# A change to a kernel

A Trainium2 kernel in raw Bass. Each change is traced through the code before it is run; then its result is given, and at the end why.

## The inputs

From the reference program:

~~~python
D_MODEL = 1024
BATCH = 1
SEQ = 256
DEPTH = 2
N_A = DEPTH // 2
N_B = DEPTH - N_A
PLE_DIM = 256
EPS = 1e-6
NEG = -1e30
BIG = 1e30
RET_HEADS = D_MODEL // 256
RET_QK_DIM = D_MODEL // RET_HEADS
RET_V_DIM = 2 * RET_QK_DIM
RET_QK_W = RET_HEADS * RET_QK_DIM
RET_V_W = RET_HEADS * RET_V_DIM
RET_CHUNK = 128
ROPE_BASE = 10000.0
NSA_DK = 128
NSA_DV = 128
NSA_W = 2 * D_MODEL
NSA_HEADS = NSA_W // NSA_DV
NSA_GROUPS = 4
NSA_HPG = NSA_HEADS // NSA_GROUPS
NSA_KV_W = NSA_GROUPS * NSA_DK
CMP_LEN = 32
CMP_STRIDE = 16
CMP_HIDDEN = 256
SEL_BLOCK = 64
N_SEL = 16
WIN = 512
Q_BLOCK = 128
DEPTH_2 = 1
CHUNK = 128
A_GROUPS = 8
A_GROUP_DIM = D_MODEL // A_GROUPS
A_WIDTH = A_GROUPS * A_GROUP_DIM
B_HEADS = 8
B_QK_DIM = 64
B_V_DIM = 2 * B_QK_DIM
B_QK_WIDTH = B_HEADS * 2 * B_QK_DIM
B_WIDTH = B_HEADS * B_V_DIM
ROPE_THETA = 10000.0
LN_EPS = 1e-5
RMS_EPS = 1e-5
DEEPNORM_ALPHA = (2 * DEPTH_2) ** 0.25
DEEPNORM_BETA = (8 * DEPTH_2) ** -0.25
IN_WIDTH = sum(IN_SIZES)
def setup_inputs(seed=0):
    out = dict(first_inputs(seed))
    for name, value in second_inputs(seed + 1).items():
        if name != "x":
            out[name + "_2"] = value
    return out
def setup_inputs(seed=0):
    import zlib
    import numpy as np
    out = dict(_drawn_inputs(seed))
    spreads = {}
    factors = {'ret_norm': 3.101,
     'ret_gn': 6.519,
     'kv_norm': 8.0,
     'cmp_pe_k': 8.0,
     'cmp_pe_v': 26.574,
     'nsa_norm': 8.0,
     'ple_norm': 24.772,
     'final_norm': 3.001,
     'a_ln_g_2': 8.0,
     'a_ln_b_2': 45.459,
     'a_b_s_2': 8.0,
     'b_lam_q1_2': 3.611,
     'b_lam_k1_2': 8.0,
     'b_lam_q2_2': 64.0,
     'b_lam_k2_2': 64.0,
     'b_subln_g_2': 31.88}
    for name, (base, spread) in spreads.items():
        noise = np.random.default_rng([zlib.crc32(name.encode()), seed]).standard_normal(out[name].shape)
        drawn = base * np.exp(spread * noise) if base else spread * noise
        out[name] = __import__('jax').numpy.asarray(drawn.astype(out[name].dtype))
    for name, factor in factors.items():
        out[name] = (out[name] * factor).astype(out[name].dtype)
    return out
~~~

## The kernel

This version passes the check below. Parts that the changes do not touch are left out, as marked.

~~~python
from contextlib import ExitStack
import numpy as np
import concourse.bass as bass
from concourse import mybir
F32 = mybir.dt.float32
F32R = mybir.dt.float32r
I32 = mybir.dt.int32
ALU = mybir.AluOpType
ACT = mybir.ActivationFunctionType
AX_X = mybir.AxisListType.X
P = 128
D = 1024
T = 256
MT = T // P
KD = D // P
# ... lines 16 to 19 left out
NH, NG, HPG, DK = 16, 4, 4, 128
NSA_W = NH * DK
CMP_LEN, CMP_STRIDE, CMP_HID = 32, 16, 256
# ... lines 23 to 31 left out
BH, BQK, BV = 8, 64, 128
# ... lines 33 to 37 left out
RAW_SLOTS = 3
SPLIT_SLOTS = 4
AHEAD = 3
CH = 2048
MISC = 4
WARM = (4, 3)
HALF = 512
# ... lines 45 to 76 left out
COLUMNS = {"ple0": KD, "kv": KD, "nsa": KD, "ple1": KD, "fin": KD, "ret_gn": RH * RV // P,
           "sub_ln": 1, "pe_k": CMP_LEN, "pe_v": CMP_LEN, "a_bs": AG}
class Plan:
    def __init__(self):
        self.sched = []
        self.chunks = []
# ... lines 83 to 91 left out
    def block(self, name, chunks, orient, xt):
        self.blocks[name] = dict(chunks=chunks, orient=orient, xt=xt)
    def half(self, name, i, part):
        b = self.blocks[name]
        key = b["chunks"][i][0]
        n = len(b["chunks"])
        if part == 0:
            self.chunk_no[key] = len(self.chunks)
            self.chunks.append(b["chunks"][i])
# ... lines 101 to 103 left out
            self.sched.append(("chunk", name, i, first, i == n - 1, 0))
        else:
            self.uses += 1
            self.used_up[self.chunk_no[key]] = self.uses
            self.sched.append(("chunk", name, i, False, i == n - 1, 1))
        self.opened = 1 - part
        self.upto[name] = len(self.chunks)
        self.done_at[name] = self.uses
    def run(self, name, parts=None):
        b = self.blocks[name]
        n = len(b["chunks"])
        for i in (range(n) if parts is None else parts):
            key = b["chunks"][i][0]
            if key not in self.chunk_no:
                self.chunk_no[key] = len(self.chunks)
                self.chunks.append(b["chunks"][i])
            last_use = b["chunks"][i][6]
            self.uses += 1
            if last_use:
                self.used_up[self.chunk_no[key]] = self.uses
            first = name not in self.block_no
            if first:
                self.block_no[name] = len(self.block_no)
            self.sched.append(("chunk", name, i, first, i == n - 1))
        self.upto[name] = len(self.chunks)
        self.done_at[name] = self.uses
    def slots(self, lent_from, lent_to):
        self.slot, self.slot_before = [], []
        last_in = [None] * SPLIT_SLOTS
        for c in range(len(self.chunks)):
            n = SPLIT_SLOTS - 1 if lent_from <= c < lent_to else SPLIT_SLOTS
            i = min(range(n), key=lambda j: -1 if last_in[j] is None else last_in[j])
# ... lines 136 to 141 stand in the diff
            n += 1
        return n
    def misc(self, *name):
        self.misc_no[name] = len(self.misc_no)
        self.sched.append(("misc", name))
        self.upto[name] = len(self.chunks) - self.opened
FIRST_CUTS = (0, 1, 2, 4, 6, 8)
def weight_blocks(plan, w):
    def std(name, src, col, ktiles, orient, xt, kper=4, cuts=None):
        cuts = cuts or range(0, ktiles + 1, kper)
        ch = []
        for c, (k0, k1) in enumerate(zip(cuts, cuts[1:])):
            rows = src[k0 * P:k1 * P, col:col + HALF]
            ch.append(((name, c), rows.rearrange("(k p) n -> p k n", p=P), range(k0, k1), HALF, 0, HALF, True))
        plan.block(name, ch, orient, xt)
# ... lines 157 to 163 stand in the diff
        std(f"ret_g{h}", rw, 4 * D + h * HALF, KD, "nat", "A")
    for n, src in enumerate([w["ple_w_emb"][0], w["ple_w_emb"][1], w["w_ple_2"][0]]):
        for i in range(2):
            std(f"emb{n}_{i}", src, i * HALF, 2, "nat", "P", kper=2)
    for i in range(2):
        std(f"ple0_{i}", w["ple_w_gate"][0], i * HALF, KD, "nat", "A")
        std(f"ple1_{i}", w["ple_w_gate"][1], i * HALF, KD, "nat", "C")
        std(f"ple2_{i}", w["w_ple_gate_2"][0], i * HALF, KD, "nat", "A")
        std(f"nsa_out{i}", w["nsa_w_out"][0], i * HALF, 16, "nat", "AB")
    for i, part in enumerate(["kc", "vc", "ks", "vs", "kw", "vw"]):
        std(part, w["kv_w"], i * HALF, KD, "nat" if part in ("vs", "vw") else "tr", "B")
    for kv in "kv":
        src = w[f"cmp_w1_{kv}"]
        ch = [((f"cmp_{kv}", c), src[c * 8 * P:(c + 1) * 8 * P, :].rearrange("(k p) n -> p k n", p=P),
               range(c * 8, c * 8 + 8), CMP_HID, 0, CMP_HID, True) for c in range(CMP_LEN // 8)]
        plan.block(f"cmp_{kv}", ch, "cmp", "cmp")
    nw = w["nsa_w_in"][0]
    for g in range(NG):
        std(f"nsa_q{g}", nw, g * HALF, KD, "tr", "C")
        std(f"nsa_g{g}", nw, NSA_W + g * HALF, KD, "tr", "C")
    plan.block("nsa_b", [(("nsa_b", 0), nw[:, 2 * NSA_W:2 * NSA_W + 3 * NH].rearrange("(k p) n -> p k n", p=P),
                          range(KD), 3 * NH, 0, 3 * NH, True)], "gate", "C")
    w2 = w["w_in_2"][0]
    for s, seg in enumerate(["ua", "va", "za", "qh", "kh", "vh", "zb", "ga", "gb"]):
        for i in range(2):
            std(f"{seg}{i}", w2, s * D + i * HALF, KD, "nat", "A")
    for i in range(2):
        std(f"wa{i}", w["w_branch_a_2"][0], i * HALF, KD, "nat", "B")
        std(f"wb{i}", w["w_branch_b_2"][0], i * HALF, KD, "nat", "C")
        std(f"wo{i}", w["w_out_2"][0], i * HALF, KD, "nat", "B")
# ... lines 194 to 197 left out
def tensor_order(plan):
    r, m = plan.run, plan.misc
    def norm(n, pairs=range(4)):
        for j in pairs:
            m("norm", n, j)
    norm("ret")
    for i in range(2):
# ... lines 205 to 207 left out
        r(f"ret_k{i}")
# ... lines 209 to 224 left out
    norm("ple0", (0, 1))
# ... lines 226 to 228 left out
    norm("ple0", (2, 3))
# ... lines 230 to 235 left out
    norm("kv")
    r("kc")
    r("vc")
    r("ks", [0])
    r("cmp_k", [0])
    r("ks", [1])
# ... lines 242 to 283 left out
    norm("ple1", (0, 1))
    plan.half("nsa_out1", 3, 1)
    r("ple1_0", [0])
    norm("ple1", (2, 3))
# ... lines 288 to 291 left out
    norm("fin", (0, 1))
    r("emb2_1")
    r("ple2_0", [0])
    norm("fin", (2, 3))
# ... lines 296 to 322 left out
    for h in range(BH):
        m("D", h, 0)
        m("D", h, 1)
# ... lines 326 to 345 left out
    r("wo0", [0])
    m("mT", 2)
    m("mT", 3)
    r("wo1", [0])
    r("wo0", [1])
    r("wo1", [1])
def xt_order():
    o = [("norm", "ret", j) for j in range(4)] + [("p", 0)]
    for h in range(RH):
        o += [("onT", h, 0), ("onT", h, 1)]
    o += [("norm", "ple0", j) for j in range(4)] + [("p", 1)]
    o += [("norm", "kv", j) for j in range(4)] + [("cmp", "k"), ("norm", "nsa", 0), ("norm", "nsa", 1)]
    o += [("cmp", "v"), ("norm", "nsa", 2), ("norm", "nsa", 3)]
    for g in range(NG):
        o += [("PV", g, 0), ("PV", g, 1)]
    o += [("p", 2)]
    o += [("norm", "ple1", j) for j in range(4)]
    o += [("norm", "fin", j) for j in range(4)]
    o += [(n, j) for n in ("yaT", "obT", "mT") for j in range(4)]
    return {n: i for i, n in enumerate(o)}
# ... lines 366 to 373 stand in the diff
             "nsa_q": "nsa", "nsa_g": "nsa"}
    for k, n in pairs.items():
        if name.startswith(k):
            return ("norm", n, two)
    if name == "nsa_b":
        return ("norm", "nsa", j // 2)
    if name in ("kc", "vc", "ks", "vs", "kw", "vw"):
        return ("norm", "kv", two)
    if name.startswith("ret_out"):
        return ("onT", i, 1)
    if name.startswith("nsa_out"):
        return ("PV", i, 1)
    if name.startswith("emb"):
        return ("p", int(name[3]))
    if name.startswith("cmp"):
        return ("cmp", name[-1])
    if name.startswith("wa"):
        return ("yaT", two)
    if name.startswith("wb"):
        return ("obT", two)
    if name.startswith("wo"):
        return ("mT", two)
    return ("norm", "fin", two)
def build(nc, w, consts, ret_consts, out):
    plan = Plan()
# ... lines 399 to 404 stand in the diff
            return ctx.enter_context(nc.sbuf_tensor(name, shape, dt))
        def sem(name):
            return ctx.enter_context(nc.semaphore(name))
        raw = [sb(f"raw{i}", [P, CH]) for i in range(RAW_SLOTS)]
        whi = [sb(f"whi{i}", [P, CH], F32R) for i in range(SPLIT_SLOTS)]
        wlo = [sb(f"wlo{i}", [P, CH], F32R) for i in range(SPLIT_SLOTS)]
        xhi = {s: sb(f"xhi{s}", [P, KD, T], F32R) for s in "ABC"}
        xlo = {s: sb(f"xlo{s}", [P, KD, T], F32R) for s in "ABC"}
        phi = sb("phi", [P, 2, T], F32R)
        plo = sb("plo", [P, 2, T], F32R)
        keysA_last = sb("keysA_last", [P, KEYS_A], F32R)
        h = sb("h", [P, MT, D])
        const_w = {k: v.shape[1] for k, v in shape_constants().items()}
        const_w.update(COLUMNS)
        trig_w = const_w["cos"] + const_w["sin"]
        head = sb("head", [P, P + KD])
        cbuf = sb("cbuf", [P, sum(const_w[k] for k in CONST_ORDER + list(COLUMNS))])
        cv, at = {"ident": head[:, 0:P], "ret": head[:, P:P + KD]}, 0
        for k in CONST_ORDER + list(COLUMNS):
            cv[k] = cbuf[:, at:at + const_w[k]]
            at += const_w[k]
        ident = cv["ident"]
        gains = sb("gains", [P, 2, D])
        gain = [gains[:, i] for i in range(2)]
        p_in = sb("p_in", [P, PLE // P, T])
        ssq = sb("ssq", [P, MT, 2])
# ... lines 431 to 434 left out
        small = sb("small", [P, 160])
# ... lines 436 to 440 left out
        def carve(name, n, shape=None, start=None):
            a = here[0] if start is None else start
# ... lines 443 to 446 left out
            return ap if shape is None else ap.rearrange(shape[0], **shape[1])
# ... lines 448 to 454 left out
        on = k3("on", 1024, MT)
# ... lines 456 to 460 left out
        rc, at = {}, 0
        for k in RET_CONST_ORDER:
            rc[k] = rbuf[:, at:at + const_w[k]]
            at += const_w[k]
# ... lines 465 to 481 left out
        for i, K in enumerate((P, T)):
            prob.append(carve(f"prob{i}", 4 * 2 * K).rearrange("p (h a k) -> p h a k", h=4, a=2))
            probc.append(carve(f"probc{i}", 4 * 16).rearrange("p (h k) -> p h k", h=4))
        PT = k3("PT", 4 * 512, 4)
        keysA = [[(whi[SPLIT_SLOTS - 1][:, (4 * lo + g) * KEYS_A:(4 * lo + g + 1) * KEYS_A] if 4 * lo + g < 7
                   else keysA_last[:]) for g in range(NG)] for lo in range(2)]
        keysB = [[wlo[SPLIT_SLOTS - 1][:, (4 * lo + g) * 2 * P:(4 * lo + g + 1) * 2 * P] for g in range(NG)]
# ... lines 489 to 493 left out
        nmax = [small[:, 16 + 12 * i:28 + 12 * i] for i in range(2)]
        lsum = [small[:, 40 + 12 * i:52 + 12 * i] for i in range(2)]
        rsc = [small[:, 64 + 12 * i:76 + 12 * i] for i in range(2)]
# ... lines 497 to 503 left out
        embs = [emb, gains, k3("emb2", 2048, MT, start=10240)]
        q2T = k3("q2T", 2048, BH, start=9216)
        k2T = k3("k2T", 2048, BH)
        turn1 = carve("turn1", 512)
        turn2 = carve("turn2", 512)
        gtmp = [carve("gtmp0", 1024, start=8192), carve("gtmp1", 1024, start=regions["turn1"])]
        aT = [carve(f"aT{i}", 384) for i in range(2)]
        qk = [k3(f"qk{i}", 1024, MT, start=1024 * i) for i in range(2)]
        pd = [carve(f"pd{i}", 768, start=768 * i) for i in range(2)]
        ob = carve("ob", 512)
        vh = k3("vh", 2048, MT, start=regions["ua"])
        sz = k3("sz", 2048, MT, start=regions["za"])
        merged = k3("merged", 2048, MT, start=regions["wsT"])
        lamv = k3("lamv", 256, 4, start=regions["turn1"])
        turns = [k3(f"turns{i}", 64, MT) for i in range(4)]
        rot = sb("rot", [P, 2, MT, BQK // 2])
        posi = sb("posi", [P, MT], I32)
        lams = small[:, 88:96]
        sub_gain = small[:, 96:97]
        ms4 = small[:, 100:104]
        rs4 = small[:, 104:108]
        nm = [small[:, 108 + 4 * i:112 + 4 * i] for i in range(2)]
        ls = [small[:, 116 + 4 * i:120 + 4 * i] for i in range(2)]
        rl = [small[:, 124 + 4 * i:128 + 4 * i] for i in range(2)]
        root_fin = small[:, 132:134]
        raw_in = [sem(f"raw_in{i}") for i in range(RAW_SLOTS)]
        hi_done = sem("hi_done")
        lo_done = sem("lo_done")
        chunk_used = sem("chunk_used")
        misc_full = [sem(f"misc_full{i}") for i in range(MISC)]
        operand_hi_done = sem("operand_hi_done")
        operand_ready = sem("operand_ready")
        x_in = [sem(f"x_in{i}") for i in range(MT)]
        const_in = sem("const_in")
        head_in = sem("head_in")
        trig_in = sem("trig_in")
        decay_in = sem("decay_in")
        warm_set = sem("warm_set")
        roots_spread = sem("roots_spread")
        first_tile = sem("first_tile")
        h_final = sem("h_final")
        p_rows_in = sem("p_rows_in")
        gain_in = [sem(f"gain_in{i}") for i in range(2)]
        residual_piece = sem("residual_piece")
        squares_summed = sem("squares_summed")
        root_asked = sem("root_asked")
        root_done = sem("root_done")
        rows_normed = sem("rows_normed")
        ret_rotated = sem("ret_rotated")
        ret_values_ready = sem("ret_values_ready")
# ... lines 554 to 628 left out
        nat_no = {n: i for i, n in enumerate(n for n in plan.block_no if plan.blocks[n]["orient"] == "nat")}
        def tile_wait(eng, name, m):
            if m == 0:
                eng.wait_ge(first_tile, nat_no[name] + 1)
            else:
                block_wait(eng, name)
        block_names, misc_names = list(plan.block_no), list(plan.misc_no)
        freed, roots_done = {}, {}
        def signal(semaphore):
            count = [0]
            def on(ins):
                count[0] += 1
                ins.then_inc(semaphore, 1)
                return semaphore, count[0]
            return on
        NORMS = ["ret", "ple0", "kv", "ple1", "fin"]
        ones = gains[:, 0, 0:P]
        def scores_of(hd, mp, qt):
            at_ = mp * P if qt == 0 else 2 * P + mp * T
            return pd[hd % 2][:, at_:at_ + (qt + 1) * P]
# ... lines 649 to 672 stand in the diff
                sp.wait_ge(out_ready[m], half + 1)
                sp.dma_start(out[0, m * P:m * P + P, half * HALF:half * HALF + HALF],
                             h[:, m, half * HALF:half * HALF + HALF]).then_inc(stored, 16)
            sp.wait_ge(stored, 16 * 2 * MT)
        @block.gpsimd
        def _(pool):
            pows = [0]
            def rsqrt(src, dst, n):
                pool.wait_ge(root_asked, pows[0] + 1)
                nc.gpsimd.tensor_tensor(dst, src, neg_half[:, 0:n], ALU.pow).then_inc(root_done, 1)
                pows[0] += 1
            def load_gain(n):
                src, slot = broadcast[n]
                pool.dma_start(gain[slot], src.to_broadcast([P, D])).then_inc(gain_in[slot], 16)
            def load_p(n):
                if n:
                    pool.wait_ge(operand_ready, xt_no[("p", n - 1)] + 1)
                pool.dma_start(p_in[:], w["p_T"][n]).then_inc(p_rows_in, 16)
            nc.gpsimd.memset(neg_half[:], -0.5).then_inc(power_set, 1)
            pool.wait_ge(power_set, 1)
            for m in range(MT):
                rsqrt(ms[:, m:m + 1], rstd[:, m:m + 1], 1)
            roots_done["ret"] = pows[0]
            load_p(0)
            for hd in range(RH):
                rsqrt(small[:, 0:2], small[:, 2:4], MT)
# ... lines 699 to 708 left out
            for i, kv in enumerate("kv"):
# ... lines 710 to 717 left out
            for i, nm_ in enumerate(["b_lam_q1_2", "b_lam_k1_2", "b_lam_q2_2", "b_lam_k2_2"]):
# ... lines 719 to 733 left out
            pool.wait_ge(va_ready, 2)
            load_gain("ln_g")
            load_gain("ln_b")
            for j in range(BH // 2):
                rsqrt(ms4, rs4, 4)
            for m in range(MT):
                rsqrt(ms[:, m:m + 1], rstd[:, m:m + 1], 1)
                if m == 0:
                    roots_done["out"] = pows[0]
                    pool.wait_ge(gain_in[0], 48)
                pool.wait_ge(scaled, m + 1)
                piece = h[:, 0, m * HALF:m * HALF + HALF]
                nc.gpsimd.tensor_tensor(piece, piece, gain[0][:, m * HALF:m * HALF + HALF], ALU.add)\
                    .then_inc(out_ready[0], 1)
        @block.scalar
        def _(act):
            done = [0]
            xts = [0]
            def split_until(n):
                while done[0] < min(n, len(plan.chunks)):
# ... lines 754 to 764 stand in the diff
                misc_wait(act, *name)
            def before_block(name):
                split_until(plan.ahead(plan.upto[name]))
                block_wait(act, name)
            def hi_of(dst, src):
                nc.scalar.activation(dst, src, ACT.Copy).then_inc(operand_hi_done, 1)
                xts[0] += 1
            ssq_on, ssq_last = signal(squares_summed), []
            def square(m, nb, piece=None):
                if piece is not None:
                    act.wait_ge(residual_piece, piece)
                if ssq_last:
                    act.wait_ge(*ssq_last.pop())
                ssq_last.append(ssq_on(nc.scalar.activation(
                    junk[:, 0:HALF], h[:, m, nb * HALF:nb * HALF + HALF], ACT.Square, scale=float(D) ** -0.5,
                    accum_out=ssq[:, m, nb:nb + 1])))
            def squares(first, nb):
# ... lines 782 to 792 stand in the diff
                                               ACT.Copy, scale=cv[g][:, k:k + 1])
                ins.then_inc(operand_hi_done, 1)
                xts[0] += 1
            def p_hi(n):
                act.wait_ge(p_rows_in, 16 * (n + 1))
                if n:
                    block_wait(act, f"emb{n - 1}_1")
                hi_of(phi[:], p_in[:])
# ... lines 801 to 806 stand in the diff
                act.wait_ge(x_in[m], 16)
                for nb in range(2):
                    square(m, nb)
                split_until(len(FIRST_CUTS) + m)
            def y_hi(hd):
                act.wait_ge(const_in, 16)
                for j in range(2):
                    misc_wait(act, "onT", hd, j)
                    for f in range(2):
                        k = 4 * hd + 2 * j + f
                        ins = nc.scalar.activation(xhi["BC"[k // KD]][:, k % KD], bank("onT", hd, j)[:, f * T:f * T + T],
                                                   ACT.Copy, scale=cv["ret_gn"][:, k:k + 1])
                    ins.then_inc(operand_hi_done, 1)
                    xts[0] += 1
            split_until(plan.ahead(plan.upto["ret_k1"]))
            act.wait_ge(root_done, roots_done["ret"])
            p_hi(0)
            for hd in range(RH):
                before_block(f"ret_v{hd}")
                if hd >= 2:
                    misc_wait(act, "o", hd - 2, 1)
                for m in range(MT):
                    ins = nc.scalar.activation(ret_v[hd % 2][:, m], pair(f"ret_v{hd}")[m][:], ACT.Copy,
# ... lines 830 to 841 left out
            def emb_copy(n, i):
                before_block(f"emb{n}_{i}")
                for m in range(MT):
                    ins = nc.scalar.activation(embs[n][:, m, i * HALF:i * HALF + HALF],
                                               pair(f"emb{n}_{i}")[m][:], ACT.Copy)
                freed[f"emb{n}_{i}"] = emb_on(ins)
            def ple_gate(n):
                act.wait_ge(root_done, roots_done[("ple0", "ple1", "fin")[n]])
                roots = (rstd, rstd, root_fin)[n]
                for i in range(2):
                    name = f"ple{n}_{i}"
# ... lines 853 to 859 left out
            split_until(plan.ahead(plan.upto[("norm", "ple0", 0)]))
            squares(0, 0)
            norm_hi("ple0", "A", (0, 1))
# ... lines 863 to 866 left out
            norm_hi("ple0", "A", (2, 3))
            p_hi(1)
            ple_gate(0)
            def copy_block(name, dsts, on):
                before_block(name)
                for m in range(2):
                    src = pair(name)[m][:]
                    if len(dsts[m].shape) == 3:
                        src = src.rearrange("p (a t) -> p a t", a=dsts[m].shape[1])
                    ins = nc.scalar.activation(dsts[m], src, ACT.Copy)
                freed[name] = on(ins)
            def sparse_attention():
# ... lines 879 to 882 left out
                def hidden(kv):
                    before_block("cmp_" + kv)
                    act.wait_ge(hid_zero, 1)
                    for r in (0, SECOND):
                        ins = nc.scalar.activation(hid[r:r + NBLK], pair("cmp_" + kv)[0][r:r + NBLK, 0:CMP_HID],
                                                   ACT.Copy)
# ... lines 889 to 900 left out
                def cmp_hi(i):
                    b = blk[i].rearrange("p (l c) -> p l c", c=NBLK)
                    for half in range(2):
                        ins = nc.scalar.activation(cmp_x(half)[:, :, 0:NBLK], b[:, 16 * half:16 * half + 16], ACT.Copy)
                    ins.then_inc(operand_hi_done, 1)
                    xts[0] += 1
                def queries(g):
                    name = f"nsa_q{g}"
                    before_block(name)
                    for b in range(2):
                        ins = nc.scalar.activation(q_hi[:, 2 * b:2 * b + 2],
                                                   pair(name)[b][:].rearrange("p (a t) -> p a t", a=2), ACT.Copy)
                    q_on(ins)
                def keys(name, at_):
                    before_block(name)
                    for b in range(2):
                        src = pair(name)[b][:].rearrange("p (a t) -> p a t", a=2)
                        for a in range(2):
                            nc.scalar.activation(keysA[0][2 * b + a][:, at_:at_ + P], src[:, a, 0:P], ACT.Copy)
                            ins = nc.scalar.activation(keysB[0][2 * b + a][:, at_:at_ + P], src[:, a, P:T], ACT.Copy)
# ... lines 921 to 930 left out
                keys("ks", 0)
# ... lines 932 to 940 left out
                for g in range(NG):
                    ins = nc.scalar.activation(keysA[0][g][:, 2 * P:KEYS_A],
                                               bank("kcmp")[:, g * NCMP:g * NCMP + KCMP], ACT.Copy)
# ... lines 944 to 952 left out
                nc.scalar.activation(vcmp[0:64], bank("vcmp")[0:64, :], ACT.Copy)
                signal(vcmp_hi_ready)(nc.scalar.activation(PTc[64:96], bank("vcmp")[64:96, :], ACT.Copy))
                def exps(g, qt, hd):
# ... lines 956 to 958 left out
                    for i, src in enumerate([probc[qt][:, hd, 0:NCMP], prob[qt][:, hd, 0, 0:K],
                                             prob[qt][:, hd, 1, 0:K]]):
                        j = 3 * hd + i
                        ins = nc.scalar.activation(src, src, ACT.Exp, bias=nmax[qt][:, j:j + 1], scale=-1.0,
# ... lines 963 to 973 left out
                def probsT(g, qt):
                    for kind in (("s0", "w0", "c"), ("s0", "s1", "w0", "w1", "c"))[qt]:
                        misc_wait(act, "PT", g, qt, kind)
                        if kind == "c":
                            ins = nc.scalar.activation(PTc[0:96], bank("PT", g, qt, kind)[0:96, :], ACT.Copy)
                        else:
                            ins = nc.scalar.activation(PT[:, KINDS[kind]], bank("PT", g, qt, kind), ACT.Copy)
# ... lines 981 to 1005 left out
                split_until(plan.ahead(plan.upto[("norm", "ple1", 0)]))
# ... lines 1007 to 1013 left out
            def second_block():
# ... lines 1015 to 1020 left out
                norm_hi("fin", "A", (0, 1))
                squares(12, 1)
                emb_copy(2, 1)
                norm_hi("fin", "A", (2, 3))
                ple_gate(2)
                def block_to(name, dst, func, on):
                    before_block(name)
                    for m in range(MT):
                        ins = nc.scalar.activation(dst[:, m], pair(name)[m][:], func, scale=root_fin[:, m:m + 1])
# ... lines 1030 to 1051 left out
                def to_heads(which, i):
                    dst = {"qT": q2T, "kT": k2T}[which]
                    for j in range(2):
                        before_misc(which, i, j)
                        k = 4 * i + 2 * j
                        freed[(which, i, j)] = qkT_on(nc.scalar.activation(
                            dst[:, k:k + 2, :], bank(which, i, j)[:].rearrange("p (k t) -> p k t", k=2), ACT.Copy))
                for i in range(2):
                    to_heads("qT", i)
                    block_to(f"vh{i}", half(vh, i), ACT.Copy, vh_on)
# ... lines 1062 to 1072 left out
                def exps(hd):
                    act.wait_ge(diff_scores_ready, 4 * hd + 4)
                    for mp in range(2):
                        for qt in range(2):
                            src = scores_of(hd, mp, qt)
                            j = 2 * mp + qt
                            ins = nc.scalar.activation(src, src, ACT.Exp, bias=nm[hd % 2][:, j:j + 1], scale=-1.0,
                                                       accum_out=ls[hd % 2][:, j:j + 1])
                    dx_on(ins)
                start = [i for i, st in enumerate(plan.sched) if st == ("misc", ("D", 0, 0))][0]
                for st in plan.sched[start:]:
# ... lines 1084 to 1092 left out
                    if kind == "D" and st[1][2] == 1:
                        split_until(plan.ahead(plan.upto[st[1]]))
                        exps(j)
                    elif kind == "aT":
                        before_misc("aT", j)
                        freed[("aT", j)] = aT_on(nc.scalar.activation(aT[j % 2], bank("aT", j)[:, 0:384], ACT.Copy))
                    elif kind == "ob":
                        before_misc("ob", j)
                        ob_on(nc.scalar.activation(ob, bank("ob", j)[:], ACT.Copy))
                    elif kind == "obT":
                        before_misc("obT", j)
                        nc.scalar.activation(xhi["C"][:, 2 * j:2 * j + 2, :],
                                             bank("obT", j).rearrange("p (k t) -> p k t", k=2),
                                             ACT.Copy, scale=sub_gain).then_inc(operand_hi_done, 1)
                        xts[0] += 1
                    elif kind == "mT":
                        before_misc("mT", j)
                        hi_of(xhi["B"][:, 2 * j:2 * j + 2, :], bank("mT", j).rearrange("p (k t) -> p k t", k=2))
                split_until(len(plan.chunks))
                act.wait_ge(centred, 1)
                act.wait_ge(root_done, roots_done["out"])
                for b in range(2):
                    piece = h[:, 0, b * HALF:b * HALF + HALF]
                    nc.scalar.activation(piece, piece, ACT.Copy, scale=rstd[:, 0:1]).then_inc(scaled, 1)
            second_block()
        @block.vector
        def _(dve):
            done = [0]
            xts = [0]
            n_pow = [0]
            step_on, h_on, sT_on, on_on = (signal(dve_step), signal(residual_piece), signal(ret_scores_ready),
                                                 signal(ret_rows_ready))
            xt_on, rope_on, xn_on = signal(operand_ready), signal(ret_rotated), signal(rows_normed)
            def split_until(n):
                while done[0] < min(n, len(plan.chunks)):
                    c = done[0]
# ... lines 1129 to 1135 stand in the diff
            def link(ins):
                reached = step_on(ins)
                dve.wait_ge(*reached)
                return reached
            def before_misc(*name, ahead=AHEAD):
                split_until(plan.ahead(plan.upto[name], ahead))
                misc_wait(dve, *name)
            def before_block(name):
                split_until(plan.ahead(plan.upto[name]))
                block_wait(dve, name)
            def lo_of(name, dst, src, hi):
                assert xt_no[name] == xts[0], name
                xts[0] += 1
                dve.wait_ge(operand_hi_done, xts[0])
                ins = nc.vector.tensor_tensor(dst, src, hi.bitcast(F32), ALU.subtract)
                return xt_on(ins)
            def ask_pow(ins):
                ins.then_inc(root_asked, 1)
                n_pow[0] += 1
                return root_done, n_pow[0]
            def norm_stats(n, m):
                dve.wait_ge(squares_summed, 4 * NORMS.index(n) + (3 + m if n != "ret" else 2 + 2 * m))
                return ask_pow(nc.vector.scalar_tensor_tensor(out=ms[:, m:m + 1], in0=ssq[:, m, 0:1], scalar=EPS,
                                                              in1=ssq[:, m, 1:2], op0=ALU.add, op1=ALU.add))
            def norm_rows(n, m, asked):
# ... lines 1161 to 1171 stand in the diff
                xts[0] += 1
                dve.wait_ge(operand_hi_done, xts[0])
                for k in (2 * j, 2 * j + 1):
                    ins = nc.vector.scalar_tensor_tensor(
                        out=xlo[s][:, k], in0=bank("norm", n, j)[:, (k % 2) * T:(k % 2) * T + T],
                        scalar=cv[g][:, k:k + 1], in1=xhi[s][:, k].bitcast(F32), op0=ALU.mult, op1=ALU.subtract)
                freed[("norm", n, j)] = xt_on(ins)
            def p_lo(n):
                lo_of(("p", n), plo[:], p_in[:], phi[:])
            def residual(names, n, s):
                for i, name in enumerate(names):
                    split_until(plan.ahead(plan.upto[name]))
                    for m in range(MT):
                        tile_wait(dve, name, m)
                        piece = h[:, m, i * HALF:i * HALF + HALF]
                        freed[name] = h_on(nc.vector.tensor_tensor(piece, piece, pair(name)[m][:], ALU.add))
                    if i == 0:
                        norm_lo(n, s, (0, 1))
                for m in range(MT):
                    norm_stats(n, m)
# ... lines 1192 to 1195 left out
            def ple_add(n, norm):
                for i in range(2):
                    split_until(plan.ahead(plan.upto[f"ple{n}_{i}"]))
                    dve.wait_ge(ple_emb_ready, 2 * n + 2 if n < 2 else 6)
                    for m in range(MT):
# ... lines 1201 to 1204 left out
                        if norm:
# ... lines 1206 to 1209 left out
                        if norm == "kv" and i == 1 and m == 0:
                            asked = norm_stats(norm, 0)
                if norm == "kv":
                    finish_norm(norm, asked)
            nc.vector.memset(gains[:, 0, 0:T], 1.0).then_inc(warm_set, 1)
            norm_lo("ret", "A")
            norm_stats("ret", 0)
            asked = norm_stats("ret", 1)
# ... lines 1218 to 1221 left out
            split_until(plan.chunk_no[("ret_k0", 1)] + 1)
# ... lines 1223 to 1228 left out
            for i in range(2):
                for which, dst in (("q", ret_qT), ("k", ret_kT)):
                    name = f"ret_{which}{i}"
                    before_block(name)
                    for j in range(2):
# ... lines 1234 to 1238 left out
                        nc.vector.tensor_tensor(dst[:, k], rope1[:, 0:T], rope2[:, T:2 * T], ALU.subtract)
                        ins = nc.vector.tensor_tensor(dst[:, k + 1], rope1[:, T:2 * T], rope2[:, 0:T], ALU.add)
# ... lines 1241 to 1250 left out
            def group_norm(hd):
# ... lines 1252 to 1255 left out
                asked = ask_pow(nc.vector.tensor_scalar(small[:, 0:2], aggr[:, :, 1], EPS, None, ALU.add))
# ... lines 1257 to 1264 left out
                for m in range(MT):
                    ins = nc.vector.tensor_scalar(on[:, m], on[:, m], small[:, 2 + m:3 + m], None, ALU.mult)
                on_on(ins)
            def gated(hd):
                for j in range(2):
# ... lines 1270 to 1273 left out
                    for f in range(2):
                        k = 4 * hd + 2 * j + f
                        x = "BC"[k // KD]
                        ins = nc.vector.scalar_tensor_tensor(
                            out=xlo[x][:, k % KD], in0=bank("onT", hd, j)[:, f * T:f * T + T],
                            scalar=cv["ret_gn"][:, k:k + 1], in1=xhi[x][:, k % KD].bitcast(F32),
# ... lines 1280 to 1287 left out
            residual(["ret_out0", "ret_out1"], "ple0", "A")
            p_lo(1)
            ple_add(0, "kv")
            def sparse_attention():
# ... lines 1292 to 1304 left out
                def blocks(i, name):
                    before_block(name)
                    pe_rows = cv[("pe_k", "pe_v")[i]]
                    dst = blk[i].rearrange("p (l g n) -> p l g n", l=CMP_LEN, g=NG)
                    for b in range(2):
# ... lines 1310 to 1314 left out
                        ins = nc.vector.tensor_tensor(dst[:, :, 2 * b:2 * b + 2, :], win, add, ALU.add)
                    freed[name] = blk_on(ins)
                key_lo_on = signal(keys_lo_ready)
                def keys_lo(name, at_, n):
                    dve.wait_ge(keys_hi_ready, n)
                    for b in range(2):
                        src = pair(name)[b][:].rearrange("p (a t) -> p a t", a=2)
                        for a in range(2):
                            g = 2 * b + a
                            nc.vector.tensor_tensor(keysA[1][g][:, at_:at_ + P], src[:, a, 0:P],
                                                    keysA[0][g][:, at_:at_ + P].bitcast(F32), ALU.subtract)
                            ins = nc.vector.tensor_tensor(keysB[1][g][:, at_:at_ + P], src[:, a, P:T],
# ... lines 1327 to 1350 left out
                split_until(plan.ahead(plan.upto["ks"]))
                keys_lo("ks", 0, 1)
# ... lines 1353 to 1445 left out
            def second_block():
# ... lines 1447 to 1453 left out
                norm_lo("fin", "A", (0, 1))
                for m in range(MT):
                    asked = norm_stats("fin", m)
                norm_lo("fin", "A", (2, 3))
# ... lines 1458 to 1464 left out
                pos_f = small[:, 130:132]
# ... lines 1466 to 1526 left out
                for i in range(2):
                    for which in range(2):
                        name = ("qh", "kh")[which] + str(i)
                        before_block(name)
                        for m in range(MT):
# ... lines 1532 to 1540 left out
                            dst = qk[which][:, m].rearrange("p (a s b) -> p a s b", s=2, b=BQK // 2)
                            nc.vector.tensor_tensor(dst[:, :, 0], t1[:, :, 0], t2[:, :, 1], ALU.subtract)
                            dve.wait_ge(*qk_on(nc.vector.tensor_tensor(dst[:, :, 1], t1[:, :, 1], t2[:, :, 0],
# ... lines 1544 to 1547 left out
                def scores(hd, mp):
                    before_misc("D", hd, mp)
                    ps = bank("D", hd, mp)
# ... lines 1551 to 1557 left out
                    freed[("D", hd, mp)] = reached
# ... lines 1559 to 1576 left out
                start = [i for i, st in enumerate(plan.sched) if st == ("misc", ("D", 0, 0))][0]
                for st in plan.sched[start:]:
# ... lines 1579 to 1600 left out
                    if kind == "D":
# ... lines 1602 to 1661 left out
        def _(pe):
            def operand(blk, k, m0, m1):
# ... lines 1664 to 1666 left out
                if len(s) == 2:
                    s, k = s[k // KD], k % KD
                return xhi[s][:, k, m0:m1], xlo[s][:, k, m0:m1]
            def chunk(name, i, first, last, part=None):
                blk = plan.blocks[name]
                key, _, ks, width, off, cols, _ = blk["chunks"][i]
# ... lines 1673 to 1676 left out
                pe.wait_ge(lo_done, c + 1)
                n = len(ks) * width
                hi = whi[plan.slot[c]][:, 0:n].rearrange("p (k n) -> p k n", n=width)
                lo = wlo[plan.slot[c]][:, 0:n].rearrange("p (k n) -> p k n", n=width)
                ps = acc[b % 2]
                ins = None
                if blk["orient"] == "nat" and last:
                    for m in range(MT):
# ... lines 1685 to 1687 left out
                        for j, k in enumerate(ks):
# ... lines 1689 to 1693 left out
                            ins = nc.tensor.matmul(o, xl, hi[:, j], start=False, stop=(j == len(ks) - 1))
# ... lines 1695 to 1697 left out
                for j, k in enumerate(ks):
                    if part is not None and j // 2 != part:
# ... lines 1700 to 1703 left out
                    start, stop = first and j == 0, last and j == len(ks) - 1
# ... lines 1705 to 1711 left out
                    elif blk["orient"] == "tr":
# ... lines 1713 to 1733 left out
            def transposes(dst, srcs):
                for i, (s, n) in enumerate(srcs):
                    ins = nc.tensor.transpose(dst[:, i * P:i * P + P], s, ident)
                return ins
            def misc(name):
# ... lines 1739 to 1743 left out
                if kind == "norm":
                    j = name[2]
                    if name[1] == "ret":
                        if j == 0:
                            for m in range(MT):
                                pe.wait_ge(x_in[m], 16)
                                if m == 0:
                                    pe.wait_ge(head_in, 16)
                                for k in range(KD):
                                    to = bank("norm", "ret", k // 2)
# ... lines 1754 to 1758 left out
                    else:
                        if name[1] == "kv":
                            pe.wait_ge(rows_normed, MT)
                            src = xn_kv
                        else:
                            pe.wait_ge(residual_piece, 4 * (NORMS.index(name[1]) - 1) + MT * (1 + j // 2))
                            src = h
                        ins = transposes(ps, [(src[:, m, k * P:k * P + P], P) for k in (2 * j, 2 * j + 1)
# ... lines 1767 to 1866 left out
                elif kind in ("yaT", "mT"):
                    j = name[1]
                    if kind == "yaT":
                        pe.wait_ge(gated_a_ready, j + 1)
                        src = ua
                    else:
                        pe.wait_ge(merged_ready, MT * (1 + j // 2))
                        src = merged
                    ins = transposes(ps, [(src[:, m, k * P:k * P + P], P) for k in (2 * j, 2 * j + 1)
# ... lines 1876 to 1882 left out
                elif kind == "D":
# ... lines 1884 to 1910 left out
            def ones_products(n):
                for _ in range(n):
                    nc.tensor.matmul(acc[1][1][:, 0:T], ones, gains[:, 0, 0:T], start=True, stop=True)
            pe.wait_ge(warm_set, 1)
            ones_products(WARM[0])
            for step in plan.sched:
                if step[0] == "chunk":
                    chunk(*step[1:])
                else:
                    misc(step[1])
                    if step[1] == ("norm", "ret", 3):
# ... lines 1922 to 1926 left out
def kernel(**inputs):
# ... lines 1928 to 1942 left out
    args["head"] = give("head", _np.ascontiguousarray(_np.concatenate(
# ... lines 1944 to 1956 left out
    out = nc.dram_tensor("out_0_dram", (1, T, D), _mybir.dt.float32, kind="ExternalOutput").ap()
# ... lines 1958 to 1960 left out
~~~

## The check

Each version is built for the chip and then run in the instruction-level simulator with its race detector on. The run must end, and the outputs must be finite and agree with the reference within bounds. A version can fail by a data race, a semaphore race, a deadlock, NaN or inf, wrong values, a read of memory that it has not written, or a refusal by the build. The simulator fills memory that was never written with NaN and refuses most reads of bytes that still belong to an earlier tile.

## Change 1, to the kernel above

~~~diff
--- before.py
+++ after.py
@@ -136,6 +136,21 @@
             self.slot.append(i)
             self.slot_before.append(last_in[i])
             last_in[i] = c
+    def raws(self):
+        self.raw, self.raw_before = [], []
+        small = len(FIRST_CUTS) - 1
+        last_in = [None] * RAW_SLOTS
+        at = 0
+        for c, (_, _, ks, width, *_) in enumerate(self.chunks):
+            if c < small:
+                i, at = at // CH, at + len(ks) * width
+                self.raw.append((i, at - len(ks) * width - i * CH, (c, c - 3)[c > 2] + 1))
+                self.raw_before.append(None)
+            else:
+                i = (c - 3) % RAW_SLOTS
+                self.raw.append((i, 0, (c - 3) // RAW_SLOTS + 1 + (2, 1, 0)[i]))
+                self.raw_before.append(last_in[i])
+            last_in[i] = c
     def ahead(self, upto, most=AHEAD):
         n = upto
         while n < min(upto + most, len(self.chunks)) and (self.slot_before[n] is None or self.slot_before[n] < upto - 1):
@@ -157,7 +172,7 @@
     rw = w["ret_w_in"][0]
     for i in range(2):
         std(f"ret_q{i}", rw, i * HALF, KD, "tr", "A", cuts=FIRST_CUTS if i == 0 else None)
-        std(f"ret_k{i}", rw, D + i * HALF, KD, "tr", "A", cuts=(0, 2, 4, 8) if i == 0 else None)
+        std(f"ret_k{i}", rw, D + i * HALF, KD, "tr", "A")
         std(f"ret_out{i}", w["ret_w_out"][0], i * HALF, 16, "nat", "BC")
     for h in range(RH):
         std(f"ret_v{h}", rw, 2 * D + h * HALF, KD, "nat", "A")
@@ -366,8 +381,6 @@
 def xt_needed(name, i, j):
     if name == "ret_q0":
         return ("norm", "ret", (FIRST_CUTS[i] + j) // 2)
-    if name == "ret_k0":
-        return ("norm", "ret", (0, 1, 2)[i] + j // 2)
     half = min(i, 1)
     two = 2 * half + j // 2
     pairs = {"ret_q": "ret", "ret_k": "ret", "ret_v": "ret", "ret_g": "ret", "ple0_": "ple0", "ple1_": "ple1",
@@ -399,6 +412,7 @@
     weight_blocks(plan, w)
     tensor_order(plan)
     plan.slots(plan.chunk_no[("kc", 0)], plan.upto[("T", NG - 1, 1, HPG - 1)] + AHEAD)
+    plan.raws()
     xt_no = xt_order()
     with ExitStack() as ctx:
         def sb(name, shape, dt=F32):
@@ -649,24 +663,25 @@
         block = ctx.enter_context(nc.Block())
         broadcast = {"fin": (w["final_norm"].unsqueeze(0), 0), "a_g": (w["a_ln_g_2"], 1), "a_b": (w["a_ln_b_2"], 0),
                      "ln_g": (w["ln_g_2"], 1), "ln_b": (w["ln_b_2"], 0)}
+        def raw_part(c):
+            i, at, _ = plan.raw[c]
+            return raw[i][:, at:at + len(plan.chunks[c][2]) * plan.chunks[c][3]]
         def cmp_x(half):
             return (xhi, xlo)[half]["A"][:].rearrange("p k t -> p (k t)").rearrange("p (l c) -> p l c", c=P)
         @block.sync
         def _(sp):
             for m in range(MT):
                 sp.dma_start(h[:, m], w["x"][0, m * P:m * P + P]).then_inc(x_in[m], 16)
-                if m == 0:
-                    sp.dma_start(head[:], w["head"]).then_inc(head_in, 16)
             for c, (key, src, ks, width, *_) in enumerate(plan.chunks):
-                if c >= RAW_SLOTS:
-                    sp.wait_ge(lo_done, c - RAW_SLOTS + 1)
+                if plan.raw_before[c] is not None:
+                    sp.wait_ge(lo_done, plan.raw_before[c] + 1)
                 n = len(ks) * width
-                dst = raw[c % RAW_SLOTS][:, 0:n].rearrange("p (k n) -> p k n", n=width)
-                sp.dma_start(dst, src).then_inc(raw_in[c % RAW_SLOTS], 16)
+                sp.dma_start(raw_part(c).rearrange("p (k n) -> p k n", n=width), src).then_inc(raw_in[plan.raw[c][0]], 16)
                 if c == 5:
                     sp.dma_start(rbuf[:, 0:trig_w], ret_consts[:, 0:trig_w]).then_inc(trig_in, 16)
                 if c == 8:
                     sp.dma_start(rbuf[:, trig_w:], ret_consts[:, trig_w:]).then_inc(decay_in, 16)
+                if c == 10:
                     sp.dma_start(cbuf[:], consts).then_inc(const_in, 16)
             for i in range(2 * MT):
                 m, half = divmod(i, 2)
@@ -754,11 +769,10 @@
                     c = done[0]
                     key, _, ks, width, *_ = plan.chunks[c]
                     size = len(ks) * width
-                    act.wait_ge(raw_in[c % RAW_SLOTS], 16 * (c // RAW_SLOTS + 1))
+                    act.wait_ge(raw_in[plan.raw[c][0]], 16 * plan.raw[c][2])
                     if plan.slot_before[c] is not None:
                         act.wait_ge(chunk_used, plan.used_up[plan.slot_before[c]])
-                    nc.scalar.activation(whi[plan.slot[c]][:, 0:size], raw[c % RAW_SLOTS][:, 0:size],
-                                         ACT.Copy).then_inc(hi_done, 1)
+                    nc.scalar.activation(whi[plan.slot[c]][:, 0:size], raw_part(c), ACT.Copy).then_inc(hi_done, 1)
                     done[0] += 1
             def before_misc(*name, ahead=AHEAD):
                 split_until(plan.ahead(plan.upto[name], ahead))
@@ -782,11 +796,13 @@
                 for m in range(MT):
                     square(m, nb, first + nb * MT + m + 1)
             def norm_hi(n, s, pairs=range(4)):
+                if n == "ret":
+                    split_until(1)
                 for j in pairs:
                     before_misc("norm", n, j, ahead=0 if n == "ret" else 1 + j // 2)
                     norm_hi_pair(n, n, s, j)
                     if n == "ret":
-                        split_until(j + 2 if j else 2)
+                        split_until(j + 2)
             def norm_hi_pair(n, g, s, j):
                 for k in (2 * j, 2 * j + 1):
                     ins = nc.scalar.activation(xhi[s][:, k], bank("norm", n, j)[:, (k % 2) * T:(k % 2) * T + T],
@@ -801,6 +817,9 @@
             junk = arena[:, 8704:8704 + HALF]
             v_on, sg_on = signal(ret_values_ready), signal(ret_gate_ready)
             emb_on, sig_on = signal(ple_emb_ready), signal(ple_gate_ready)
+            act.dma_start(head[:], w["head"]).then_inc(head_in, 16)
+            act.wait_ge(warm_set, 1)
+            nc.scalar.activation(ssq[:, 0, 0:1], gains[:, 0, 0:1], ACT.Copy)
             act.wait_ge(head_in, 16)
             norm_hi("ret", "A")
             for m in range(MT):
@@ -1129,7 +1148,7 @@
                     key, _, ks, width, *_ = plan.chunks[c]
                     size = len(ks) * width
                     dve.wait_ge(hi_done, c + 1)
-                    nc.vector.tensor_tensor(wlo[plan.slot[c]][:, 0:size], raw[c % RAW_SLOTS][:, 0:size],
+                    nc.vector.tensor_tensor(wlo[plan.slot[c]][:, 0:size], raw_part(c),
                                             whi[plan.slot[c]][:, 0:size].bitcast(F32),
                                             ALU.subtract).then_inc(lo_done, 1)
                     done[0] += 1
@@ -1161,11 +1180,13 @@
                 dve.wait_ge(*asked)
                 xn_on(nc.vector.tensor_scalar(xn_kv[:, m], h[:, m], rstd[:, m:m + 1], None, ALU.mult))
             def norm_lo(n, s, pairs=range(4)):
+                if n == "ret":
+                    split_until(1)
                 for j in pairs:
                     before_misc("norm", n, j, ahead=0 if n == "ret" else 1 + j // 2)
                     norm_lo_pair(n, n, s, j)
                     if n == "ret":
-                        split_until(j + 2 if j else 2)
+                        split_until(j + 2)
             def norm_lo_pair(n, g, s, j):
                 name = ("norm", g, j)
                 assert xt_no[name] == xts[0], name
~~~

### Trace

1. The diff, hunk by hunk.
 - `raws()`: a new table giving, per chunk, a raw buffer, an offset, a semaphore count and the previous holder.
 - `ret_k0` loses its cuts (0, 2, 4, 8) and gets two chunks of four k-tiles.
 - `xt_needed` loses its `ret_k0` case.
 - `plan.raws()` is called after `plan.slots(...)`.
 - `raw_part(c)` replaces `raw[c % RAW_SLOTS][:, 0:n]`; the SP loads use `raw_in[plan.raw[c][0]]`; the `head` load leaves SP; the `cbuf` load moves from c == 8 to c == 10.
 - ACT split: the wait becomes `16 * plan.raw[c][2]`, and the source becomes `raw_part(c)`.
 - `norm_hi` and `norm_lo`: `split_until(1)` first, then `split_until(j + 2)`.
 - ACT prologue: the `head` DMA, a wait on `warm_set`, a one-column Copy from `gains` to `ssq[:, 0, 0:1]`.
 - DVE split: source `raw_part(c)`.

2. The table by hand. `FIRST_CUTS = (0, 1, 2, 4, 6, 8)` gives small = 5 and sizes 512, 512, 1024, 1024, 1024.
 - c=0: raw 0, offset 0, count 1. c=1: raw 0, offset 512, count 2. c=2: raw 0, offset 1024, count 3.
 - c=3: raw 1, offset 0, count 1. c=4: raw 1, offset 1024, count 2.
 - c=5: i = 2, count 0+1+0 = 1, no previous holder.
 - c=6: i = 0, count 1+1+2 = 4, before = 2. c=7: i = 1, count 1+1+1 = 3, before = 4. c=8: i = 2, count 1+1+0 = 2, before = 5. c=9: i = 0, count 2+1+2 = 5.
 Each count equals the number of loads issued on that semaphore, and no chunk crosses column 2048. The ranges of c=0..4 are disjoint. The arithmetic closes, given `ret_q0` first in the plan; its run call is in lines left out, but `small` and the first-cut code depend on it.

3. Can a raw buffer be overwritten too early? c=6 takes all 2048 columns of raw 0, held by chunks 0, 1 and 2. SP does `sp.wait_ge(lo_done, plan.raw_before[c] + 1)`, so 3. DVE splits chunks in order from a strict FIFO, with each increment on the instruction itself, so 3 means all three were read. ACT's read precedes through `dve.wait_ge(hi_done, c + 1)`. c=7 waits for 5, covering chunks 3 and 4. Reuse is ordered.

4. Does each load's completion wait name one load? Before the change, chunk c on `raw_in[c % 3]` was issued only after `lo_done` reached c - 2, so the previous load on that semaphore had been consumed. One load was in flight per semaphore.
 After the change `raw_before` is None for c=0, 1, 2, 3, 4. SP issues, with no wait between, three DMAs to `raw[0]`, all `.then_inc(raw_in[0], 16)`, and then two to `raw[1]`, both on `raw_in[1]`.
 ACT for chunk 0 executes `act.wait_ge(raw_in[0], 16 * 1)`. All three loads can be in flight, and together they bring 48.

5. Could queue order rescue that wait? The Trainium skill's DMA page says the increment is made of up to 16 separate engine completions, and that completion is not FIFO per issuing engine. Its page states this very arrangement: with two DMAs in flight on one semaphore, a wait for 16·(k+1) can pass before DMA k has landed, because the later one's engines fill the count. Here 15 completions of chunk 0 plus one of chunk 1 reach 16 while a share of chunk 0 is missing. The same holds at 32 for chunk 1, and at 16 on `raw_in[1]` for chunk 3 against chunk 4. Only 48 (chunk 2) and 32 (chunk 4) are the full sums of what can be in flight, since c=6 and c=7 are held back by `lo_done`.
 Is there another edge from chunk 0's DMA to ACT's read? `split_until` has only this wait and `chunk_used`, which is skipped where `slot_before` is None. DVE reads the same bytes behind `hi_done`, so it inherits the gap. Nothing else orders the read: a finding, present on every schedule as an ambiguous wait.

6. Does the new order of splits deadlock? ACT `split_until(1)` needs chunk 0 alone. `split_until(j + 2)` at j=3 reaches chunk 4. With four split slots, chunk 4 takes the slot of chunk 0 and waits for its use on PE. PE passes the four `norm` transposes, which have four misc banks, then chunk 0, whose operand pair 0 has been made on both engines. DVE follows the same order. Later, `split_until(len(FIRST_CUTS) + m)` reaches 6, then 7; DVE's `split_until(plan.chunk_no[("ret_k0", 1)] + 1)` also means 7. SP for c=6 needs `lo_done` 3, reached after j=1. No cycle shows in the printed lines.

7. `ret_k0` in two chunks and `xt_needed`. Chunk i covers k-tiles 4i to 4i+3, four tiles of 512 = 2048 columns, which fits CH. The general rule gives two = 2·half + j//2: chunk 0 needs pairs 0 and 1, chunk 1 pairs 2 and 3. Correct.

8. The moved `head` load. ACT issues it, which is an HWDGE queue, then waits `head_in` 16; PE waits `head_in` too. DVE reads `cv["ret"]` behind `operand_hi_done`, which ACT raises after its own `head_in` wait. Closed. The `cbuf` load at c == 10 keeps `const_in`, and the reader `y_hi` waits 16 on it.

9. The added Copy. Its source `gains[:, 0, 0:1]` is written by DVE's memset, which raises `warm_set`, and ACT waits for it. Its destination `ssq[:, 0, 0:1]` is later rewritten by `square(0, 0)` as `accum_out`. Nothing waits on the Copy's completion in between, whereas the squares chain themselves with `act.wait_ge(*ssq_last.pop())`. Both writes are on one engine. DVE reads `ssq` only behind `squares_summed`, which the square itself raises. This is a suspicion, and it comes after step 5 in time.

10. Weighing. Counts, buffer reuse, slots and the head load hold. The firm fault is step 5: several in-flight loads share `raw_in[0]` and `raw_in[1]`, while intermediate values are awaited. It is met at ACT's first chunk split. The values may well come out right in one simulated timing, but the race detector should report a wait that a different load's increments can meet. The forecast is a semaphore race.

Verdict before the run: it fails with a semaphore race (chance of passing: 14 in 100).

### Result

The version failed with a semaphore race.

~~~text
SemaphoreRace: Activation (I-442) waits for semaphore $100 raw_in0 >= 16, which can be met by SP (I-54) (incremented it to 16) and also by SP (I-56) (incremented it to 48): on hardware the wait may pass after either.
~~~

## Trying a fix

Step 5 found this fault: Activation's wait `raw_in0 >= 16` is chunk 0's, and SP's I-54 and I-56 are unordered loads on `raw_in[0]`. `raw_in[1]` has the same slip. Six loads start without a wait, so six rotating semaphores repair both and keep all six in flight.

~~~diff
--- before.py
+++ after.py
@@ -145,9 +145,9 @@
             if c < small:
                 i, at = at // CH, at + len(ks) * width
-                self.raw.append((i, at - len(ks) * width - i * CH, (c, c - 3)[c > 2] + 1))
+                self.raw.append((i, at - len(ks) * width - i * CH))
                 self.raw_before.append(None)
             else:
                 i = (c - 3) % RAW_SLOTS
-                self.raw.append((i, 0, (c - 3) // RAW_SLOTS + 1 + (2, 1, 0)[i]))
+                self.raw.append((i, 0))
                 self.raw_before.append(last_in[i])
             last_in[i] = c
@@ -541,5 +541,5 @@
         rl = [small[:, 124 + 4 * i:128 + 4 * i] for i in range(2)]
         root_fin = small[:, 132:134]
-        raw_in = [sem(f"raw_in{i}") for i in range(RAW_SLOTS)]
+        raw_in = [sem(f"raw_in{i}") for i in range(len(FIRST_CUTS))]
         hi_done = sem("hi_done")
         lo_done = sem("lo_done")
@@ -665,5 +665,5 @@
                      "ln_g": (w["ln_g_2"], 1), "ln_b": (w["ln_b_2"], 0)}
         def raw_part(c):
-            i, at, _ = plan.raw[c]
+            i, at = plan.raw[c]
             return raw[i][:, at:at + len(plan.chunks[c][2]) * plan.chunks[c][3]]
         def cmp_x(half):
@@ -677,5 +677,5 @@
                     sp.wait_ge(lo_done, plan.raw_before[c] + 1)
                 n = len(ks) * width
-                sp.dma_start(raw_part(c).rearrange("p (k n) -> p k n", n=width), src).then_inc(raw_in[plan.raw[c][0]], 16)
+                sp.dma_start(raw_part(c).rearrange("p (k n) -> p k n", n=width), src).then_inc(raw_in[c % len(raw_in)], 16)
                 if c == 5:
                     sp.dma_start(rbuf[:, 0:trig_w], ret_consts[:, 0:trig_w]).then_inc(trig_in, 16)
@@ -770,5 +770,5 @@
                     key, _, ks, width, *_ = plan.chunks[c]
                     size = len(ks) * width
-                    act.wait_ge(raw_in[plan.raw[c][0]], 16 * plan.raw[c][2])
+                    act.wait_ge(raw_in[c % len(raw_in)], 16 * (c // len(raw_in) + 1))
                     if plan.slot_before[c] is not None:
                         act.wait_ge(chunk_used, plan.used_up[plan.slot_before[c]])
~~~

Chunks 0 to 5 get one semaphore each. Chunk 6 returns to `raw_in[0]` after `lo_done` 3, chunk 7 to `raw_in[1]` after 5, and later chunks after c - 2, so chunk c - 6 is consumed by then. Three more semaphores are needed, whose total rests on left-out lines. The warm Copy's write to `ssq` could be the next complaint, but chunk 4's `chunk_used` wait orders it before the first square. A pass is likely. Chance of passing: 86 in 100.

The patched version passed the check.

The run confirms that the counts and the semaphore total fit the check; the patched version was not run on a chip. The patch cures the fault. Chunk c returns to the semaphore of chunk c - 6 only after that chunk has been split, so one load at a time is in flight per semaphore. No wait was added for SP and no overlap is given up; the price is three semaphores.

## Why change 1 failed

The deciding rule comes from the Trainium skill's DMA page: a DMA's 16 is the sum of up to 16 engine completions, so two DMAs in flight on one semaphore can satisfy a threshold meant for one. Before the change `sp.wait_ge(lo_done, c - RAW_SLOTS + 1)` kept one load in flight per semaphore. A chip could be harmed: the page reports stale data from this arrangement in one test program on trn2.

The trace in hindsight. Steps 4 and 5 decided the case, and both hold. The predicted ambiguity at 32 and on `raw_in[1]` follows from the code, but no run showed it by itself, since the message names only the first wait. Steps 2 and 6 rest on left-out lines for the run order of `ret_q0` and `ret_k0`. Step 9 says "Nothing waits on the Copy's completion in between", but ACT's `chunk_used` wait for chunk 4 likely does so by way of `hi_done`, `lo_done` and PE's use of chunk 0; the increment of `chunk_used` stands in left-out lines. The patched version keeps the added Copy, the head load and the new splits, so for the check the open points of steps 6 and 9 are settled, and the pass agrees with step 8.

To carry over. Where several DMAs can be in flight at once on one semaphore, check for each wait the increments that it does not count. Such an increment is safe when it is ordered after the wait or after the increments that the wait counts. If it is ordered after neither, the wait names no single load, even where every count matches the issue order.
